# A change to a kernel

A Trainium2 kernel in raw Bass. Each change is traced through the code before it is run; then its result is given, and at the end why.

## The inputs

From the reference program:

~~~python
D_MODEL = 1024
BATCH = 1
SEQ = 512
DEPTH = 1
N_HEADS = 16
HEAD_DIM = 64
N_KV = 4
HPG = N_HEADS // N_KV
ATTN_DIM = N_HEADS * HEAD_DIM
KV_DIM = N_KV * HEAD_DIM
CMP_BLOCK = 32
CMP_STRIDE = 16
CMP_HIDDEN = 256
SEL_BLOCK = 64
N_SEL = 16
WINDOW = 512
Q_BLOCK = 128
FORCE_BONUS = 1e4
LRU_WIDTH = 1024
LRU_BLOCKS = 16
LRU_BW = LRU_WIDTH // LRU_BLOCKS
CONV_W = 4
LRU_C = 8.0
D_FF = -(-8 * D_MODEL // 768) * 256
IN_DIM = ATTN_DIM + 6 * KV_DIM + 3 * N_HEADS + 2 * LRU_WIDTH + 2 * D_MODEL
EPS = 1e-6
DEPTH_2 = 2
GRID_W = 64
ROPE_THETA = 10000.0
NEG_INF = -1e30
N_GROUPS = 4
GROUP_WIDTH = D_MODEL // N_GROUPS
MIX_WIDTH = N_GROUPS * GROUP_WIDTH
D_FF_2 = 256 * ((8 * D_MODEL // 3 + 255) // 256)
NA_HEAD_DIM = 64
NA_HEADS = GROUP_WIDTH // NA_HEAD_DIM
NA_KH = 8
NA_KW = 16
MLA_HEADS = 4
MLA_V = GROUP_WIDTH // MLA_HEADS
MLA_NOPE = 64
MLA_ROPE = 32
MLA_Q_RANK = D_MODEL // 4
MLA_KV_RANK = D_MODEL // 8
DIFF_HEADS = 4
DIFF_V = GROUP_WIDTH // DIFF_HEADS
def setup_inputs(seed=0):
    out = dict(first_inputs(seed))
    for name, value in second_inputs(seed + 1).items():
        if name != "x":
            out[name + "_2"] = value
    return out
def setup_inputs(seed=0):
    import zlib
    import numpy as np
    out = dict(_drawn_inputs(seed))
    spreads = {}
    factors = {'norm1_g': 4.44,
     'q_norm_g': 8.0,
     'k_norm_g': 8.0,
     'cmp_pos_k': 8.0,
     'cmp_b1_k': 8.0,
     'cmp_b2_k': 8.0,
     'cmp_b1_v': 6.263,
     'cmp_b2_v': 3.48,
     'lru_ba': 8.0,
     'lru_bi': 8.0,
     'norm2_g': 3.509,
     'na_q_norm_2': 4.889,
     'na_k_norm_2': 4.862,
     'mla_q_lat_norm_2': 4.467,
     'mla_q_norm_2': 5.121,
     'mla_k_norm_2': 4.423,
     'diff_q_norm_2': 5.297,
     'diff_k_norm_2': 7.058,
     'diff_subln_2': 2.979,
     'gqa_q_norm_2': 6.218,
     'gqa_k_norm_2': 5.61,
     'ffn2_norm_2': 2.892,
     't5_bias_2': 3.555,
     'na_rpb_2': 4.652}
    for name, (base, spread) in spreads.items():
        noise = np.random.default_rng([zlib.crc32(name.encode()), seed]).standard_normal(out[name].shape)
        drawn = base * np.exp(spread * noise) if base else spread * noise
        out[name] = __import__('jax').numpy.asarray(drawn.astype(out[name].dtype))
    for name, factor in factors.items():
        out[name] = (out[name] * factor).astype(out[name].dtype)
    return out
~~~

## The kernel

This version passes the check below. Parts that the changes do not touch are left out, as marked.

~~~python
from contextlib import ExitStack
import math
import numpy as np
import concourse.bass as bass
from concourse import mybir
F32 = mybir.dt.float32
F32R = mybir.dt.float32r
ACT = mybir.ActivationFunctionType
ALU = mybir.AluOpType
AX = mybir.AxisListType
P = 128
T = 512
TB = T // P
D = 1024
KC = D // P
F = 2816
FC = F // P
EPS = 1e-6
RING = 4
AHEAD = 3
UNIT = KC * P
NH, NG, HPG, HD = 16, 4, 4, 64
ATT = NH * HD
KV = NG * HD
CMP_L, CMP_S, CMP_H = 32, 16, 256
NCMP = T // CMP_S - 1
LRU = 1024
O_KV = ATT
O_GATE = O_KV + 6 * KV
O_LRUX = O_GATE + 3 * NH
O_LRUG = O_LRUX + LRU
O_MERGE = O_LRUG + LRU
# ... lines 33 to 48 left out
        self.sem, self.total, self.base = sem, 0, 0
# ... lines 50 to 59 left out
    rows, at = {}, [0, 0]
# ... lines 61 to 161 left out
def plan_weights(k, w):
    plan = []
    def unit(*loads):
        plan.append(list(loads))
    def block(m, kc0, kc, col, cols):
        unit((lambda s: s[:, 0:kc * cols].rearrange("p (c m) -> p c m", c=kc), m[:, kc0:kc0 + kc, col:col + cols]))
    def halves(m, col_a, col_b):
        def view(h):
            return lambda s: s.rearrange("p (c m) -> p c m", c=KC)[:, :, 64 * h:64 * h + 64]
        unit((view(0), m[:, :, col_a:col_a + 64]), (view(1), m[:, :, col_b:col_b + 64]))
    def ffn(gate, up, down):
        plan.append((rows_by_chunk(gate), rows_by_chunk(up)))
# ... lines 174 to 188 left out
    for name in ("cmp_w1_k", "cmp_w1_v"):
        w1 = w[name][0].rearrange("l d f -> (l d) f").rearrange("(j p) f -> p j f", p=P)
        for j in range(0, 16, 4):
            unit((lambda s: s.rearrange("p (j f) -> p j f", j=4), w1[:, j:j + 4, :]))
# ... lines 193 to 219 left out
        for c in (4, 5):
            block(m2, 0, KC, O_C + c * P, P)
        block(m2, 0, KC, O_D + 384, P)
        block(rows_by_chunk(w["mla_w_uq_2"][l]), 0, 2, 0, 4 * MD)
        block(rows_by_chunk(w["mla_w_ukv_2"][l]), 0, 1, 0, 4 * P)
        wo2 = rows_by_chunk(w["w_out_2"][l])
        for j in range(KC):
            block(wo2, 0, KC, j * P, P)
        ffn(w["ffn2_w_gate_2"][l], w["ffn2_w_up_2"][l], w["ffn2_w_down_2"][l])
    return plan
def plan_landings(k, plan):
    k.landed_need, k.entries, k.load_next = [], list(plan), 0
    landed = [0] * RING
    for entry in plan:
        for loads in ([len(entry)] if isinstance(entry, list) else [1] * (2 * FC)):
            slot = len(k.landed_need) % RING
            landed[slot] += 16 * loads
            k.landed_need.append(landed[slot])
    k.units = len(k.landed_need)
def load_weights(k, upto):
    @k.block.sync
    def _(sp):
        while k.entries and k.load_next < upto:
            entry, n = k.entries.pop(0), k.load_next
# ... lines 244 to 260 stand in the diff
    slot = n % RING
# ... lines 262 to 272 stand in the diff
        act_split(k, act, k.act_next)
        k.act_next += 1
def dve_splits(k, dve, n):
    while k.dve_next <= min(n, k.units - 1):
        dve_split(k, dve, k.dve_next)
        k.dve_next += 1
def products(k, out, slot, kcs, cols, col0, hi, lo, start=True, stop=True, stride=None, before=None):
    mm, stride = k.nc.tensor.matmul, stride or cols
    for kc in range(kcs):
# ... lines 282 to 288 stand in the diff
    return last
def stage(k):
    for s in k.signals:
        s.base = s.total
def handover(k, pe_waits=True):
    k.phase += 1
    n = k.phase
    done = {"tensor": k.pe_finished.sem, "scalar": k.act_finished.sem, "vector": k.dve_finished.sem,
            "gpsimd": k.pool_finished.sem}
# ... lines 298 to 318 left out
def update(k, make, write, written, gain, units=0):
    nc = k.nc
    stage(k)
    n0, per = k.unit, units // KC
# ... lines 323 to 337 left out
    def _(act):
        for j in range(KC):
            act_splits(k, act, n0 + (j + 1) * per - 1 + AHEAD)
# ... lines 341 to 351 left out
    def _(dve):
        def low(j):
            dve.wait_ge(*k.h_hi.at(j + 1))
            nc.vector.scalar_tensor_tensor(out=k.hlo[:, j, :], in0=k.xT[:, j, :], scalar=gain[:, j:j + 1],
                                           in1=k.hhi[:, j, :].bitcast(F32), op0=ALU.mult, op1=ALU.subtract)\
                .then_inc(*k.h_lo.up())
        for j in range(KC):
            dve_splits(k, dve, n0 + (j + 1) * per - 1 + AHEAD)
# ... lines 360 to 366 left out
    k.unit += units
def add_product(k, hi, lo, kcs, scale, ready):
    nc, n0, c0, per = k.nc, k.unit, k.chunk, len(kcs)
    sem, total = ready.all()
    def make(pe, j):
# ... lines 372 to 374 left out
        at = 0
        for u, kc in enumerate(kcs):
            n = n0 + j * per + u
            pe.wait_ge(k.lo_split.sem, n + 1)
            products(k, k.bank[(c0 + j) % 4][:, :], n % RING, kc, P, 0, lambda c, at=at: hi(at + c),
                     lambda c, at=at: lo(at + c), start=u == 0, stop=u == per - 1,
                     before=None if j else lambda c, at=at: input_ready(at + c)).then_inc(k.units_done.sem, 1)
            at += kc
    def write(dve, j):
        dve.wait_ge(k.units_done.sem, n0 + (j + 1) * per)
# ... lines 385 to 388 left out
def ffn(k, scale, gain):
    nc = k.nc
    stage(k)
    with ExitStack() as mem:
        def sb(name, shape, dt=F32):
            return mem.enter_context(nc.sbuf_tensor(k.name(name), shape, dt))
        uhi, ulo = sb("uhi", [P, FC, T], F32R), sb("ulo", [P, FC, T], F32R)
        gate, up, th = sb("gate", [P, 2, T]), sb("up", [P, 2, T]), sb("th", [P, 2, T])
        n0, c0, loops = k.unit, k.chunk, FC // 2
        bank = [k.bank[(c0 + u) % 4] for u in range(4)]
        @k.block.tensor
        def _(pe):
            pe.wait_ge(*k.h_lo.all())
            with pe.Fori(0, loops) as i:
                for u in range(4):
                    pe.wait_ge(k.lo_split.sem, i * 4 + (n0 + u + 1))
                    pe.wait_ge(k.acc_read.sem, i * 4 + (c0 + u - 3))
                    products(k, bank[u][:, :], (n0 + u) % RING, KC, P, 0, lambda c: k.hhi[:, c, :],
                             lambda c: k.hlo[:, c, :]).then_inc(k.units_done.sem, 1)
        @k.block.scalar
        def _(act):
            act_splits(k, act, n0 + AHEAD - 1)
            with act.Fori(0, loops) as i:
                for e in range(2):
                    for u in (2 * e, 2 * e + 1):
                        act_split(k, act, n0 + u + AHEAD, i * 4)
# ... lines 415 to 418 left out
                    nc.scalar.copy(uhi[:, bass.ds(i * 2 + e, 1), :], gate[:, e:e + 1, :])\
# ... lines 420 to 422 left out
        def _(dve):
            dve.wait_ge(*k.rinv_ready.all())
            dve_splits(k, dve, n0 + AHEAD - 1)
            with dve.Fori(0, loops) as i:
                for e in range(2):
                    u = 2 * e
                    dve_split(k, dve, n0 + u + AHEAD, i * 4)
                    dve.wait_ge(k.units_done.sem, i * 4 + (n0 + u + 1))
                    nc.vector.tensor_tensor(gate[:, e, :], bank[u][:, :], k.rinv[:, :], ALU.mult)\
                        .then_inc(k.acc_read.sem, 1)
                    dve_split(k, dve, n0 + u + 1 + AHEAD, i * 4)
                    dve.wait_ge(k.units_done.sem, i * 4 + (n0 + u + 2))
# ... lines 435 to 444 left out
                    nc.vector.tensor_tensor(ulo[:, bass.ds(i * 2 + e, 1), :], gate[:, e:e + 1, :],
                                            uhi[:, bass.ds(i * 2 + e, 1), :].bitcast(F32), ALU.subtract)\
                        .then_inc(*k.u_lo.up(loops))
            k.dve_next += 2 * FC
        k.unit += 2 * FC
# ... lines 450 to 453 left out
def project(k, chunks, into, heads, norms=None):
    nc = k.nc
    stage(k)
    n0, c0 = k.unit, k.chunk
    n = len(chunks)
    bank = lambda c: k.bank[(c0 + c) % 4]
# ... lines 460 to 468 left out
    def _(pe):
        pe.wait_ge(*k.h_lo.all())
        for c in range(n + 1):
            if c < n:
                rows = chunks[c]["rows"]
                pe.wait_ge(k.lo_split.sem, n0 + c + 1)
                if c0 + c >= 4:
                    pe.wait_ge(k.acc_read.sem, c0 + c - 3)
                products(k, bank(c)[0:rows, :], (n0 + c) % RING, KC, rows, 0, lambda j: k.hhi[:, j, :],
                         lambda j: k.hlo[:, j, :]).then_inc(k.units_done.sem, 1)
# ... lines 479 to 499 left out
    def _(act):
        for c in range(n + 1):
            act_splits(k, act, n0 + min(c, n - 1) + AHEAD)
            if c < n:
# ... lines 504 to 511 left out
                if "blocks" in ch:
                    both, hi, _, _ = ch["blocks"]
                    act.wait_ge(*k.both_ready.at(blocked.index(c) + 1))
                    nc.scalar.copy(hi, both).then_inc(*k.dup_hi.up())
# ... lines 516 to 522 left out
            if c == scaled:
# ... lines 524 to 527 left out
                nc.scalar.copy(rhi[0:heads, :], rn[0:heads, :]).then_inc(*k.rn_split.up())
            for i in beside(c):
                if "reorder" in items[i]:
                    act.wait_ge(*k.xn_done.at(i + 1))
                    nc.scalar.copy(*items[i]["reorder"]).then_inc(*k.reordered.up())
    @k.block.vector
    def _(dve):
# ... lines 535 to 546 left out
        def low(c):
            both, hi, lo, _ = chunks[c]["blocks"]
            dve.wait_ge(*k.dup_hi.at(blocked.index(c) + 1))
            nc.vector.tensor_tensor(lo, both, hi.bitcast(F32), ALU.subtract).then_inc(*k.dup_lo.up())
        for c in range(n + 1):
            dve_splits(k, dve, n0 + min(c, n - 1) + AHEAD)
            if c < n:
# ... lines 554 to 558 left out
                dve.wait_ge(k.units_done.sem, n0 + c + 1)
# ... lines 560 to 589 left out
        for e, src in enumerate(chunk["turn"][b:b + 4]):
# ... lines 591 to 594 left out
def copy_tiles(k, act, chunk):
    for b in range(0, len(chunk["turn"]), 4):
# ... lines 597 to 600 left out
        src = k.bank[6 + j % 2][:, :].rearrange("p (e c) -> p e c", e=4)[:, :, 0:width]
        if "heads" in chunk:
            src = src.rearrange("p e (h d) -> p e h d", h=chunk["heads"])
        k.nc.scalar.copy(chunk["tiles"][:, b:b + 4], src).then_inc(k.tiles_copied.sem, 1)
def head_scales(k, rn, rhi, rlo, heads):
# ... lines 606 to 619 left out
    def _(act):
        act.wait_ge(*inverted)
        nc.scalar.copy(rhi[0:heads, :], rn[0:heads, :]).then_inc(*k.rn_split.up())
# ... lines 623 to 628 left out
def normalize(k, items, back, rhi, rlo, heads, tmp=None):
# ... lines 630 to 653 left out
    def _(act):
        for i in range(n):
            it = items[i]
            if "split" in it:
                act.wait_ge(*k.xn_done.at(i + 1))
                nc.scalar.copy(it["split"][0], it["out"]).then_inc(*k.lat_hi.up())
# ... lines 660 to 683 left out
                last = nc.vector.scalar_tensor_tensor(out=part, in0=it["src"][a:b], scalar=it["gain"][a:b],
                                                      in1=k.bank[5 - i % 2][a:b, :], op0=ALU.mult, op1=ALU.mult)
# ... lines 686 to 707 left out
    sb = lambda name, shape: mem.enter_context(nc.sbuf_tensor(k.name(name), shape, F32))
# ... lines 709 to 892 left out
    t, at = k.rows[name]
    return k.vec[:, t, at + row:P]
def first_block(k, w):
    nc = k.nc
    with ExitStack() as block_mem:
        def sb(name, shape, dt=F32, mem=block_mem, side=None):
            return mem.enter_context(nc.sbuf_tensor(k.name(name), shape, dt, side=side))
        with ExitStack() as att_mem:
# ... lines 901 to 907 left out
            q_mem = att_mem.enter_context(ExitStack())
            with ExitStack() as scale_mem:
# ... lines 910 to 913 left out
                with ExitStack() as dup_mem:
                    dhi = [sb(f"dhi{b}", [P, CMP_S, 32, NG], F32R, dup_mem) for b in range(2)]
                    dlo = [sb(f"dlo{b}", [P, CMP_S, 32, NG], F32R, dup_mem) for b in range(2)]
                    with ExitStack() as mem:
                        first_projection(k, mem, otok, kT, vals, gates, dhi, dlo, back, scales)
                        handover(k)
                    with ExitStack() as mem:
# ... lines 921 to 923 left out
                cmp_mem = ExitStack()
# ... lines 925 to 934 left out
            with ExitStack() as mem:
# ... lines 936 to 946 left out
def first_projection(k, mem, otok, kT, vals, gates, dhi, dlo, back, scales):
    nc = k.nc
    sb = lambda name, shape: mem.enter_context(nc.sbuf_tensor(k.name(name), shape, F32))
# ... lines 950 to 962 left out
    for b in range(2):
        for c in range(2):
            chunks.append(dict(rows=P, dest=tmp[:, c, :], turn_rows=(0, P),
                               turn=[tmp[:, c, i * P:(i + 1) * P] for i in range(TB)], heads=2,
                               tiles=vals[b][:, :, 2 * c:2 * c + 2, 0:HD]))
    chunks.append(dict(rows=3 * NH, dest=tmp[0:3 * NH, 0, :], turn_rows=(0, 3 * NH),
# ... lines 969 to 971 left out
def first_norms(k, otok, q, kT, back, scales):
# ... lines 973 to 985 left out
    for c in range(KC):
        halves = [(HD * e, HD * e + HD, q[HD * e:HD * e + HD, (2 * (c // HPG) + e) * HPG + c % HPG, :]) for e in range(2)]
        items.append(dict(norm=c, rows=P, src=raw_queries(otok, c), out=None, parts=halves, gain=gain))
# ... lines 989 to 991 left out
def causal_attention(k, mem, q, kT, vals, gates, otok):
    nc = k.nc
    sb = lambda name, shape: mem.enter_context(nc.sbuf_tensor(k.name(name), shape, F32))
# ... lines 995 to 1001 left out
    for h in range(NH):
        g = h // HPG
        builds.append((8 * h, 8 * (h - 1) - 1 if h >= 2 else -1, bias[:, h % 2, :], dist[:, :],
                       2.0 ** (-8.0 * (h + 1) / NH)))
        for b in range(2):
            groups.append(dict(
# ... lines 1008 to 1012 left out
def turn_split(k, tok, hi, lo):
# ... lines 1014 to 1025 left out
    def _(act):
        for c in range(KC):
            act.wait_ge(*k.side_turned.at(c + 1))
            nc.scalar.copy(hi[:, c, :], k.bank[c % 4][:, :]).then_inc(*k.side_hi.up())
    @k.block.vector
    def _(dve):
        for c in range(KC):
            dve.wait_ge(*k.side_hi.at(c + 1))
            nc.vector.tensor_tensor(lo[:, c, :], k.bank[c % 4][:, :], hi[:, c, :].bitcast(F32), ALU.subtract)\
                .then_inc(*k.side_lo.up())
def spread(ap, n, at=None):
# ... lines 1037 to 1039 left out
def compress(k, w, mem, dhi, dlo, kcmp, vcmp, gates):
    nc = k.nc
    sb = lambda name, shape, dt=F32: mem.enter_context(nc.sbuf_tensor(k.name(name), shape, dt))
    cols = NCMP * NG
    z = [sb(f"z{b}", [P, CMP_H]) for b in range(2)]
    hid = [sb(f"hid{b}", [P, CMP_H]) for b in range(2)]
    hidT, rep = sb("hidT", [P, 2, P]), sb("rep", [P, 2, NG, HPG, 32])
    w2k, w2v, b2v, b1 = sb("w2k", [P, 2, P]), sb("w2v", [P, 2, HD]), sb("b2v", [1, HD]), sb("b1", [1, 2, CMP_H])
    kraw, ksq, kroot = sb("kraw", [P, cols]), sb("ksq", [P, cols]), sb("kroot", [P, cols])
    n0 = k.unit
# ... lines 1050 to 1063 left out
    on_act, on_act_tanh, on_dve, on_dve_end = gelu_steps(
        k, lambda b: z[b][0:cols, :], lambda b: hid[b][0:cols, :], k.gelu_act, k.gelu_dve, lambda b: k.z_ready.at(b + 1))
    @k.block.tensor
    def _(pe):
        def turn(b):
            pe.wait_ge(*k.hid_ready.at(b + 1))
            for f in range(2):
                last = nc.tensor.transpose(k.bank[2 + b][:, f * P:f * P + cols], hid[b][0:cols, f * P:(f + 1) * P],
                                           k.ident[0:cols, 0:cols])
            last.then_inc(*k.hid_turned.up())
        for b in range(2):
            for j in range(16):
                n = n0 + 4 * b + j // 4
                if j % 4 == 0:
                    pe.wait_ge(k.lo_split.sem, n + 1)
# ... lines 1079 to 1085 stand in the diff
                if j % 4 == 3:
                    last.then_inc(k.units_done.sem, 1)
            if b == 0:
                pe.wait_ge(*loaded)
            nc.tensor.matmul(out, k.ones[0:1, 0:cols], b1[0:1, b, :], start=False, stop=True).then_inc(*k.hid_done.up())
        turn(0)
        pe.wait_ge(*k.hidT_ready.at(1))
        for f in range(2):
            last = nc.tensor.matmul(k.bank[4][:, 0:cols], w2k[:, f, :], hidT[:, f, 0:cols], start=f == 0, stop=f == 1)
# ... lines 1095 to 1097 left out
        nc.tensor.matmul(k.bank[5][:, 0:cols], k.mean64[:, :], ksq[:, :], start=True, stop=True)\
# ... lines 1099 to 1108 left out
    def _(act):
        act_splits(k, act, n0 + 3 + AHEAD)
        nc.scalar.activation(gates[:, :, :], gates[:, :, :], ACT.Tanh, scale=0.5).then_inc(*k.gate_tanh.up())
        act_splits(k, act, n0 + 4 + AHEAD)
        on_act(act, 0)
        on_act_tanh(act, 0)
        act_splits(k, act, n0 + 7 + AHEAD)
        act.wait_ge(*k.hid_turned.at(1))
        nc.scalar.copy(hidT[:, :, :], k.bank[2][:, 0:2 * P].rearrange("p (f c) -> p f c", f=2))\
# ... lines 1118 to 1124 left out
        for f in range(2):
            src = k.bank[3][:, f * P:f * P + cols].rearrange("p (n g) -> p g n", g=NG)
            for h in range(HPG):
                last = nc.scalar.copy(rep[:, f, :, h, 0:NCMP], src)
        last.then_inc(*k.rep_ready.up())
        act.wait_ge(*k.cmp_k.at(2))
        nc.scalar.activation(kroot[:, :], k.bank[5][:, 0:cols], ACT.Sqrt, bias=k.eps[:, 0:1])\
            .then_inc(*k.kroot_ready.up())
    @k.block.vector
    def _(dve):
        dve_splits(k, dve, n0 + 3 + AHEAD)
        dve.wait_ge(*k.gate_tanh.at(1))
        nc.vector.tensor_scalar(gates[:, :, :], gates[:, :, :], 0.5, 0.5, ALU.mult, ALU.add)
        dve_splits(k, dve, n0 + 4 + AHEAD)
        for b in range(2):
            if b == 1:
                dve_splits(k, dve, n0 + 7 + AHEAD)
                dve.wait_ge(*k.cmp_k.at(1))
                nc.vector.tensor_scalar(kraw[:, :], k.bank[4][:, 0:cols], vector(k, "cmp_b2_k")[:, 0:1], None, ALU.add)\
                    .then_inc(*k.kraw_ready.up())
            dve.wait_ge(*k.hid_done.at(b + 1))
            nc.vector.tensor_copy(z[b][0:cols, :], k.bank[b][0:cols, 0:CMP_H]).then_inc(*k.z_ready.up())
# ... lines 1147 to 1152 left out
        by_block = lambda t: t[:, 0:cols].rearrange("p (n g) -> p n g", g=NG)
# ... lines 1154 to 1160 left out
    k.unit += 8
def compressed_attention(k, mem, q, kcmp, vcmp, gates, otok, bias, mask):
    nc = k.nc
    sb = lambda name, shape: mem.enter_context(nc.sbuf_tensor(k.name(name), shape, F32))
# ... lines 1165 to 1196 left out
    def _(act):
# ... lines 1198 to 1201 left out
        for t in range(TB):
# ... lines 1203 to 1207 left out
            nc.scalar.copy(pT[:, t % 2, :], k.bank[4 + t % 2][:, :]).then_inc(*k.cp_copied.up())
            act.wait_ge(*k.co_done.at(t + 1))
            for e in range(2):
                last = nc.scalar.copy(otok[:, t, e * T:(e + 1) * T], k.bank[6 + e][:, :])
            last.then_inc(*k.co_copied.up())
    @k.block.vector
    def _(dve):
# ... lines 1215 to 1218 left out
        def subtract_minima(t):
# ... lines 1220 to 1227 left out
            nc.vector.tensor_tensor(st, st, spread(low[:, e, :], 32), ALU.subtract).then_inc(*k.cs_ready.up())
# ... lines 1229 to 1242 left out
def recurrence(k, w, lhi, llo):
    nc = k.nc
    with ExitStack() as mem:
        sb = lambda name, shape, dt=F32: mem.enter_context(nc.sbuf_tensor(k.name(name), shape, dt))
# ... lines 1247 to 1250 left out
        half, sp, e = sb("half", [P, 2, KC]), sb("sp", [P, 7, KC]), sb("sse", [P, KC])
        lam, cw, cb = vector(k, "lru_lambda"), vector(k, "conv_w"), vector(k, "conv_b")
        n0, c0 = k.unit, k.chunk
        bank = lambda c, e: k.bank[(c0 + 2 * c + e) % 4]
# ... lines 1255 to 1269 left out
        def _(pe):
            pe.wait_ge(*k.h_lo.all())
            def unit(c, e):
                n = n0 + 2 * c + e
                pe.wait_ge(k.lo_split.sem, n + 1)
                pe.wait_ge(k.acc_read.sem, c0 + 2 * c + e - 3)
                products(k, bank(c, e)[:, :], n % RING, KC, P, 0, lambda j: k.hhi[:, j, :],
                         lambda j: k.hlo[:, j, :]).then_inc(k.units_done.sem, 1)
# ... lines 1278 to 1286 left out
            for c in range(KC + 1):
                if c < KC:
                    unit(c, 0)
                if c >= 1:
                    gates(c - 1)
                if c < KC:
                    unit(c, 1)
        @k.block.scalar
        def _(act):
            act.wait_ge(*k.sp_ready.at(2))
            nc.scalar.activation(e[:, :], sp[:, 1, :], ACT.Exp, scale=-1.0).then_inc(*k.sp_exp.up())
            for c in range(KC + 1):
# ... lines 1299 to 1319 left out
                if c >= 1:
                    act.wait_ge(*k.lru_out.at(c))
                    nc.scalar.copy(lhi[:, c - 1, :], hv[:, :]).then_inc(*k.side_hi.up())
        @k.block.vector
        def _(dve):
# ... lines 1325 to 1327 left out
            nc.vector.tensor_scalar(sp[:, 0, :], lam[:, 0:KC], -1.0, None, ALU.mult).then_inc(*k.sp_ready.up())
            dve.wait_ge(*k.sp_ready.at(1))
            nc.vector.tensor_tensor(sp[:, 1, :], sp[:, 0, :], lam[:, 0:KC], ALU.max).then_inc(*k.sp_ready.up())
# ... lines 1331 to 1341 left out
            link(nc.vector.scalar_tensor_tensor(out=sp[:, 4, :], in0=sp[:, 4, :], scalar=1.0, in1=sp[:, 2, :],
                                                op0=ALU.add, op1=ALU.mult))
            link(nc.vector.tensor_scalar(sp[:, 0, :], sp[:, 0, :], 0.0, 2.0, ALU.max, ALU.mult))
            nc.vector.scalar_tensor_tensor(out=sp[:, 5, :], in0=sp[:, 4, :], scalar=4.0, in1=sp[:, 0, :], op0=ALU.mult,
                                           op1=ALU.add).then_inc(*k.sp_ready.up())
            dve.wait_ge(*k.sp_ready.at(3))
            nc.vector.tensor_scalar(sp[:, 6, :], sp[:, 5, :], -2.0, None, ALU.mult).then_inc(*k.sp_ready.up())
            link(nc.vector.memset(xb[:, 0:CONV - 1], 0.0))
            for c in range(KC + 1):
                dve_splits(k, dve, n0 + 2 * min(c, KC - 1) + 1 + AHEAD)
                if c < KC:
                    f, x, y = c % 2, xb, xc[:, c % 2, :]
                    dve.wait_ge(k.units_done.sem, n0 + 2 * c + 1)
# ... lines 1355 to 1365 left out
                    dve.wait_ge(k.units_done.sem, n0 + 2 * c + 2)
                    nc.vector.tensor_tensor(gt[:, f, :], bank(c, 1)[:, :], k.rinv[:, :], ALU.mult)\
                        .then_inc(k.acc_read.sem, 1)
                if c >= 1:
# ... lines 1370 to 1385 left out
                    nc.vector.tensor_tensor(llo[:, b, :], hv[:, :], lhi[:, b, :].bitcast(F32), ALU.subtract)\
# ... lines 1387 to 1389 left out
        k.unit += 2 * KC
        k.chunk += 2 * KC
        handover(k)
def merge(k, ahi, alo, lhi, llo):
    nc = k.nc
    with ExitStack() as mem:
        sb = lambda name, shape, dt=F32: mem.enter_context(nc.sbuf_tensor(k.name(name), shape, dt))
        mhi, mlo, g = sb("mhi", [P, KC, T], F32R), sb("mlo", [P, KC, T], F32R), sb("mg", [P, 2, T])
        n0, c0 = k.unit, k.chunk
        sides = [(k.hhi, k.hlo), (k.hhi, k.hlo), (ahi, alo), (lhi, llo)]
        bank = lambda e: k.bank[(c0 + e) % 4]
        @k.block.tensor
        def _(pe):
            for j in range(KC):
                for e, (hi, lo) in enumerate(sides):
                    n = 4 * j + e
                    pe.wait_ge(k.lo_split.sem, n0 + n + 1)
                    pe.wait_ge(k.acc_read.sem, c0 + n - 3)
                    products(k, bank(e)[:, :], (n0 + n) % RING, KC, P, 0, lambda c: hi[:, c, :],
                             lambda c: lo[:, c, :]).then_inc(k.units_done.sem, 1)
        @k.block.scalar
        def _(act):
            for j in range(KC):
                for e in range(2):
                    act_splits(k, act, n0 + 4 * j + e + AHEAD)
                    act.wait_ge(k.acc_read.sem, c0 + 4 * j + e + 1)
                    nc.scalar.activation(g[:, e, :], g[:, e, :], ACT.Tanh, scale=0.5).then_inc(*k.merge_tanh.up())
                act_splits(k, act, n0 + 4 * j + 3 + AHEAD)
                act.wait_ge(*k.merge_sum.at(j + 1))
                nc.scalar.copy(mhi[:, j, :], g[:, 0, :]).then_inc(*k.side_hi.up())
        @k.block.vector
        def _(dve):
            for j in range(KC):
                for e in range(2):
                    dve_splits(k, dve, n0 + 4 * j + e + AHEAD)
                    if j >= 1 and e == 0:
                        dve.wait_ge(*k.side_lo.at(j))
                    dve.wait_ge(k.units_done.sem, n0 + 4 * j + e + 1)
                    nc.vector.tensor_tensor(g[:, e, :], bank(e)[:, :], k.rinv[:, :], ALU.mult)\
                        .then_inc(k.acc_read.sem, 1)
                for e in range(2):
                    dve_splits(k, dve, n0 + 4 * j + 2 + e + AHEAD)
                    dve.wait_ge(k.units_done.sem, n0 + 4 * j + 2 + e + 1)
# ... lines 1433 to 1438 left out
                nc.vector.tensor_tensor(mlo[:, j, :], g[:, 0, :], mhi[:, j, :].bitcast(F32), ALU.subtract)\
                    .then_inc(*k.side_lo.up())
        k.unit += 4 * KC
# ... lines 1442 to 1445 left out
def mix(k, w, l):
    nc = k.nc
    stage(k)
    with ExitStack() as out_mem:
        def sb(name, shape, dt=F32, mem=out_mem, side=None):
            return mem.enter_context(nc.sbuf_tensor(k.name(name), shape, dt, side=side))
        with ExitStack() as qk, ExitStack() as kr_mem:
# ... lines 1453 to 1458 left out
            with ExitStack() as mem:
                msb = lambda name, shape, dt=F32: sb(name, shape, dt, mem)
                raw = msb("raws", [P, 9, T])
# ... lines 1462 to 1485 left out
                with ExitStack() as vm:
# ... lines 1487 to 1490 left out
                    def near(c):
                        moves = []
                        for cb in range(4):
                            start = min(max(16 * cb - 8, 0), GRID - 32)
                            moves.append((gat[:, c, 2 * cb:2 * cb + 2, :].rearrange("p h (r j) -> p (h r) j", j=32),
# ... lines 1496 to 1499 left out
                    chunks = [dict(rows=P, dest=raw[:, c, :], norm=c) for c in range(2)]
                    chunks += [dict(rows=P, dest=kA[:, c, :], norm=2 + c) for c in range(2)]
                    chunks += [dict(rows=P, dest=raw[:, 6 + c, :], norm=11 + c) for c in range(3)]
                    chunks += [dict(rows=P, dest=raw[:, 2 + c, :], norm=4 + c) for c in range(2)]
                    chunks += [dict(rows=P, dest=kC[:, c, :], norm=6 + c) for c in range(2)]
                    chunks += [dict(rows=P, dest=raw[:, 4 + c, :], norm=8 + c) for c in range(2)]
# ... lines 1506 to 1509 left out
                    for c in range(2):
                        by_tile = qA[:, c, :].rearrange("p (b r j) -> p r b j", b=4, r=ROWS)[:, 7::-1, 3::-1, 15::-1]
                        items.append(dict(norm=c, rows=P, src=raw[:, c, :], out=raw[:, c, :], gain=gain[:, 0:1],
                                          reorder=(by_tile, raw[:, c, :].rearrange("p (r b j) -> p r b j", b=4, r=ROWS))))
                    items += [dict(norm=2 + c, rows=P, src=kA[:, c, :], out=kA[:, c, :], gain=one("na_k_norm_2"))
                              for c in range(2)]
                    items += [dict(norm=4 + c, rows=P, src=raw[:, 2 + c, :], out=qC[:, c, T - 1::-1], gain=gain[:, 1:2])
# ... lines 1517 to 1521 left out
                with ExitStack() as tm:
# ... lines 1523 to 1525 left out
                    items = [dict(norm=11 + c, rows=P, src=raw[:, 6 + c, :], out=raw[:, 6 + c, :],
                                  gain=vector(k, *lat[c])[:, 0:1], split=(k.hhi[:, c, :], k.hlo[:, c, :]))
                             for c in range(3)]
                    items += [dict(norm=8 + c, rows=P, src=raw[:, 4 + c, :], out=qD[:, c, T - 1::-1], gain=gain[:, 2:3],
# ... lines 1530 to 1539 left out
            with ExitStack() as mem:
# ... lines 1541 to 1544 left out
        update(k, *add_product(k, lambda c: yhi[:, c, :], lambda c: ylo[:, c, :], [KC], 1.0, k.side_lo),
               vector(k, "ffn2_norm_2", KC * l), units=KC)
        handover(k, pe_waits=False)
def mixers(k, mem, l, near, latent, diff, shared, lam, ytok):
    nc = k.nc
    (qA, kA, vA), (qB, kB, vB), (qC, kC, vC), (qD, kD, vD) = near, latent, diff, shared
    bias = mem.enter_context(nc.sbuf_tensor(k.name("nabias"), [P, 4, 3, 256], F32))
    t5, wide, mask = bias_views(k, ytok)
    slot = [[k.hhi[:, 4 * s + i, :] for i in range(4)] for s in range(2)]
    apart = [[t[:, i, :] for i in range(4)] for t in (qB, kB)]
    user = list(range(0, 32, 4)) + list(range(32, 80, 8))
    ends = user[1:] + [80]
    load_weights(k, k.unit + RING)
    stage(k)
    @k.block.sync
    def _(sp):
        for done in (k.pe_finished, k.act_finished, k.dve_finished, k.pool_finished):
            sp.wait_ge(done.sem, k.phase)
        sp.wait_ge(k.tables_out, 32)
        sp.dma_start(mask, k.consts["namask"]).then_inc(*k.offsets_landed.up(by=16))
        for a in range(8):
            src = bass.AP(k.na_dram.tensor, (l * 60 + a) * 64, [[1, 16], [15 * 64, 4], [1, T]])
            sp.dma_start(wide[16 * a:16 * a + 16, :, :, :].rearrange("p h r j -> p h (r j)"), src)\
                .then_inc(*k.offsets_landed.up(by=16))
    loaded = k.offsets_landed.all()
# ... lines 1570 to 1579 left out
    ready, landed = {user[h]: k.latent_split.at(h + 1) for h in range(4)}, {}
    @k.block.sync
    def _(sp):
        def stack(u, tile, moves):
            for r, rows, src in moves:
                sp.dma_start(slot[u % 2][tile][r:r + rows].bitcast(F32), src).then_inc(k.stacked[u % 2], 16)
                k.slot_loads[u % 2] += 16
        for u in range(4, 14):
            part, v = (0, u - 4) if u < 8 else (1, u - 8) if u < 12 else (2, u - 12)
            sp.wait_ge(*k.parted.at((1 + v // 2) if u < 8 else (3 + v // 2) if u < 12 else 6))
            sp.wait_ge(*k.qk_done.at(ends[u - 2]))
# ... lines 1591 to 1607 left out
            landed[u] = ready[user[u]] = (k.stacked[u % 2], k.slot_loads[u % 2])
    def splits(dve, t):
        def latent_head(h):
            hi, lo, khi, klo = (x[0:MD] for x in slot[h % 2])
# ... lines 1612 to 1614 left out
            nc.vector.tensor_tensor(lo, qB[0:MD, h, :], hi.bitcast(F32), ALU.subtract)
            nc.vector.tensor_tensor(klo, kB[0:MD, h, :], khi.bitcast(F32), ALU.subtract).then_inc(*k.latent_split.up())
        def part(pairs):
# ... lines 1618 to 1621 left out
            for src, hi, lo in pairs:
                last = nc.vector.tensor_tensor(lo.bitcast(F32R), src, hi, ALU.subtract)
# ... lines 1624 to 1633 left out
        if t in (20, 28):
            c = (t - 20) // 8
            for u in (4 + 2 * c, 5 + 2 * c):
                dve.wait_ge(*landed[u])
            part([(qC[:, c, :], *apart[c][0:2]), (kC[:, c, :], *apart[c][2:4])])
        if t == 43:
            for u in (8, 9):
                dve.wait_ge(*landed[u])
            part([(qD[:, j, :], *apart[0][2 * j:2 * j + 2]) for j in range(2)])
        if t == 50:
            for u in (10, 11):
                dve.wait_ge(*landed[u])
            part([(kD[:, :], *apart[1][0:2])])
    groups = []
    for h in range(4):
        qhi, qlo, khi, klo = (x[0:MD] for x in slot[h % 2])
        groups.append(dict(steps=[dict(pairs=[(q[:, u * P:(u + 1) * P], key) for q, key in
# ... lines 1651 to 1653 left out
    for h in range(4):
        heads = []
        for u in range(TB):
            cb = 3 - u
            start = min(max(16 * cb - 8, 0), GRID - 32)
            keys = [slot[h % 2][i].rearrange("p (r j) -> p r j", j=GRID)[:, :, start:start + 32] for i in (1, 2)]
            heads.append(dict(pairs=[(slot[h % 2][0][:, u * P:(u + 1) * P], key) for key in keys], width=256,
                              bias=bias[:, h, {0: 0, 3: 2}.get(cb, 1), :],
                              values=[vA[:, 2 * cb + e, h, :] for e in range(2)]))
        groups.append(dict(steps=heads, out=ytok[:, :, h * 64:h * 64 + 64], add=False, factor=None))
    for h in range(4):
        for m in range(2):
            q, key = slot[h % 2][2 * m:2 * m + 2]
            groups.append(dict(steps=[dict(pairs=[(q[:, u * P:(u + 1) * P], key)], width=T,
# ... lines 1668 to 1671 left out
    for v in range(2):
        for j in range(2):
            h, keys = 2 * v + j, slot[v][2:4]
            groups.append(dict(steps=[dict(pairs=[(slot[v][j][:, u * P:(u + 1) * P], key) for key in keys], width=T,
# ... lines 1676 to 1680 left out
def diff_lambda(k, lam, l):
# ... lines 1682 to 1696 left out
    def _(dve):
        dve.wait_ge(*done)
        nc.vector.tensor_tensor(s(4), s(3), s(2), ALU.subtract).then_inc(*k.lam_dot.up())
# ... lines 1700 to 1711 left out
def latent_heads(k, w, l, kr, qB, kB, vB, gain):
    nc = k.nc
    with ExitStack() as mem:
        sb = lambda name, shape, dt=F32: mem.enter_context(nc.sbuf_tensor(k.name(name), shape, dt))
# ... lines 1716 to 1720 left out
        n0, c0 = k.unit, k.chunk
        bank = lambda c: k.bank[(c0 + c) % 4]
# ... lines 1723 to 1737 left out
        def _(pe):
            pe.wait_ge(*k.lat_lo.all())
            for e, (kcs, cols, first) in enumerate(((2, MD, 0), (1, P, 2))):
                pe.wait_ge(k.lo_split.sem, n0 + e + 1)
                for h in range(4):
                    pe.wait_ge(k.acc_read.sem, c0 + 4 * e + h - 3)
                    products(k, bank(h)[0:cols, :], (n0 + e) % RING, kcs, cols, h * cols,
                             lambda c: k.hhi[:, first + c, :], lambda c: k.hlo[:, first + c, :], stride=4 * cols)\
                        .then_inc(*k.lat_done.up())
            pe.drain().then_inc(k.units_done.sem, 2)
# ... lines 1748 to 1755 left out
        def _(act):
# ... lines 1757 to 1763 left out
            act_splits(k, act, n0 + 1 + AHEAD)
# ... lines 1765 to 1767 left out
        def _(dve):
# ... lines 1769 to 1778 left out
            dve_splits(k, dve, n0 + 1 + AHEAD)
        k.unit += 2
# ... lines 1781 to 1792 left out
def group_norms(k, l, ytok, yhi, ylo):
    nc = k.nc
    stage(k)
    with ExitStack() as mem:
        sb = lambda name, shape: mem.enter_context(nc.sbuf_tensor(k.name(name), shape, F32))
# ... lines 1798 to 1803 left out
        def _(act):
# ... lines 1805 to 1811 left out
            for c in range(KC):
# ... lines 1813 to 1821 left out
                nc.scalar.copy(yhi[:, c, :], yf[:, c % 2, :]).then_inc(*k.side_hi.up())
        @k.block.vector
        def _(dve):
# ... lines 1825 to 1844 left out
            for c in range(KC):
                dve.wait_ge(*k.side_hi.at(c + 1))
                nc.vector.tensor_tensor(ylo[:, c, :], yf[:, c % 2, :], yhi[:, c, :].bitcast(F32), ALU.subtract)\
# ... lines 1848 to 1876 left out
def store_x(k, out):
    nc = k.nc
    handover(k)
    load_weights(k, k.units)
    with ExitStack() as mem:
        xtok = mem.enter_context(nc.sbuf_tensor("xout", [P, TB, D], F32))
# ... lines 1883 to 1893 left out
        def _(act):
            for i in range(2 * TB):
                act.wait_ge(*k.x_turned.at(i + 1))
                nc.scalar.copy(xtok[:, i // 2, (i % 2) * T:(i % 2 + 1) * T], k.bank[i % 4][:, :])\
                    .then_inc(*k.x_copied.up())
        @k.block.sync
        def _(sp):
            for b in range(TB):
                sp.wait_ge(*k.x_copied.at(2 * b + 2))
                sp.dma_start(out[0, b * P:(b + 1) * P, :], xtok[:, b, :]).then_inc(k.x_stored, 16)
            sp.wait_ge(k.x_stored, 16 * TB)
SIGNALS = """hi_split lo_split units_done acc_read pe_finished act_finished dve_finished pool_finished x_new x_turned x_copied h_hi
# ... lines 1906 to 1913 left out
def build(nc, w, consts, out):
    with ExitStack() as ctx:
        sb = lambda n, shape, dt=F32: ctx.enter_context(nc.sbuf_tensor(n, shape, dt))
        sem = lambda n: ctx.enter_context(nc.semaphore(n))
# ... lines 1918 to 1920 left out
        (k.hi_split, k.lo_split, k.units_done, k.acc_read, k.pe_finished, k.act_finished, k.dve_finished,
# ... lines 1922 to 1926 left out
         k.o_read, k.o_added, k.factor_used, k.low_done, k.scale_ready, k.bias_ready, k.hid_done, k.hid_turned, k.hidT_ready, k.rep_zero, k.rep_ready, k.cmp_zero,
         k.gate_tanh, k.z_ready, k.hid_ready, k.gelu_act, k.gelu_dve, k.gelu_link, k.cmp_k, k.cmp_v,
         k.kraw_ready, k.ksq_ready, k.kroot_ready, k.kinv_ready, k.cs_done, k.cs_biased, k.cs_ready, k.cexp_done,
         k.cp_ready, k.cp_turned, k.cp_copied, k.co_done, k.co_copied, k.cs_link, k.side_turned, k.side_hi, k.side_lo,
         k.wg_zero, k.xc_ready, k.lru_gates, k.lru_tanh, k.lru_exp, k.lru_root, k.lru_out, k.lru_link, k.sp_ready, k.sp_exp,
         k.merge_tanh, k.merge_sum, k.parted, k.part_hi, k.latent_split, k.offsets_landed, k.y_sq, k.y_sums, k.y_ms, k.y_root, k.y_link, k.y_normed, k.yf_ready, k.lam_dot,
         k.lam_exp) = k.signals
        k.unit = k.chunk = k.act_next = k.dve_next = k.phase = k.turns = k.copies = k.names = 0
        def name(n):
            k.names += 1
            return f"{n}_{k.names}"
        k.name = name
        k.raw_landed = [sem(f"raw_landed{i}") for i in range(RING)]
        k.stacked, k.slot_loads = [sem(f"stacked{i}") for i in range(2)], [0, 0]
        k.x_landed, k.vec_landed, k.tables_out, k.x_stored = (sem(n) for n in ("x_landed", "vec_landed", "tables_out",
                                                                               "x_stored"))
# ... lines 1943 to 1950 stand in the diff
        k.t5_dram, k.na_dram = nc.dram_tensor("t5_by_distance", [4, 1024], F32).ap(), \
            nc.dram_tensor("na_by_offset", [LAYERS * 60 + 1, 64], F32).ap()
        k.block = ctx.enter_context(nc.Block())
        k.plan = plan_weights(k, w)
        k.rows, _ = vector_rows()
        with ExitStack() as mem:
            k.vecrows = mem.enter_context(nc.sbuf_tensor("vecrows", [P, 2, P], F32))
            k.t5 = mem.enter_context(nc.sbuf_tensor("t5", [BUCKETS, 4], F32))
            k.onehot = mem.enter_context(nc.sbuf_tensor("onehot", [BUCKETS, 1024], F32))
            k.t5row = mem.enter_context(nc.sbuf_tensor("t5row", [4, 1024], F32))
            rpb = mem.enter_context(nc.sbuf_tensor("rpb", [LAYERS * 60, 31], F32))
            pad = mem.enter_context(nc.sbuf_tensor("rpbpad", [LAYERS * 60 + 1, 64], F32))
            xtok = mem.enter_context(nc.sbuf_tensor("xtok", [P, TB, D], F32))
# ... lines 1964 to 1973 left out
def load_tables(k, w, rpb, pad, xtok):
# ... lines 1975 to 1981 left out
    for n, (t, at) in k.rows.items():
        src = w[n]
        flat = src.rearrange(" ".join("abcd"[:len(src.shape)]) + " -> (" + " ".join("abcd"[:len(src.shape)]) + ")")
        total = flat.shape[0]
        if n in REPEATED:
            size = REPEATED[n]
            rows = total // size
            loads.append((k.vecrows[at:at + rows, t, :].rearrange("r (a b) -> r a b", b=size),
                          bass.AP(src.tensor, src.offset, [[size, rows], [0, P // size], [1, size]])))
        elif n in PARTIAL:
            size = PARTIAL[n]
            rows = total // size
            loads.append((k.vecrows[at:at + rows, t, 0:size], bass.AP(src.tensor, src.offset, [[size, rows], [1, size]])))
        else:
            rows = total // P
            loads.append((k.vecrows[at:at + rows, t, :], bass.AP(src.tensor, src.offset, [[P, rows], [1, P]])))
    for tile, n in ((k.ident, "ident"), (k.ones, "ones"), (k.mean64, "mean64"), (k.onehot, "onehot")):
        loads.append((tile[:, :], k.consts[n]))
    loads.append((k.t5[:, :], w["t5_bias_2"]))
    loads.append((rpb[:, :], w["na_rpb_2"].rearrange("l h a b -> (l h a) b")))
# ... lines 2002 to 2005 left out
        for dst, src in loads[0::2]:
            act.dma_start(dst, src).then_inc(k.vec_landed, 16)
    @k.block.sync
    def _(sp):
        for b in range(TB):
            sp.dma_start(xtok[:, b, :], w["x"][0, b * P:(b + 1) * P, :]).then_inc(k.x_landed, 16)
        sp.wait_ge(*k.vec_zeroed.at(1))
        for dst, src in loads[1::2]:
            sp.dma_start(dst, src).then_inc(k.vec_landed, 16)
# ... lines 2015 to 2046 left out
~~~

## The check

Each version is built for the chip and then run in the instruction-level simulator with its race detector on. The run must end, and the outputs must be finite and agree with the reference within bounds. A version can fail by a data race, a semaphore race, a deadlock, NaN or inf, wrong values, a read of memory that it has not written, or a refusal by the build. The simulator fills memory that was never written with NaN and refuses most reads of bytes that still belong to an earlier tile.

## Change 1, to the kernel above

~~~diff
--- before.py
+++ after.py
@@ -244,17 +244,17 @@
             if isinstance(entry, list):
                 slot = n % RING
                 if n >= RING:
-                    sp.wait_ge(k.lo_split.sem, n - RING + 1)
+                    sp.wait_ge(k.units_done.sem, n - RING + 1)
                 for view, src in entry:
-                    sp.dma_start(view(k.raw[:, slot, :]), src).then_inc(k.raw_landed[slot], 16)
+                    sp.dma_start(view(k.raw[slot][:, :]), src).then_inc(k.raw_landed[slot], 16)
                 k.load_next += 1
                 continue
             with sp.Fori(0, FC // 2) as i:
                 for u in range(RING):
                     slot = (n + u) % RING
-                    sp.wait_ge(k.lo_split.sem, i * RING + (n + u - RING + 1))
+                    sp.wait_ge(k.units_done.sem, i * RING + (n + u - RING + 1))
                     src = entry[u % 2][:, :, bass.ds(i * (2 * P) + (u // 2) * P, P)]
-                    sp.dma_start(k.raw[:, slot, :].rearrange("p (c m) -> p c m", c=KC), src)\
+                    sp.dma_start(k.raw[slot][:, :].rearrange("p (c m) -> p c m", c=KC), src)\
                       .then_inc(k.raw_landed[slot], 16)
             k.load_next += 2 * FC
 def act_split(k, act, n, shift=0):
@@ -262,11 +262,12 @@
     act.wait_ge(k.raw_landed[slot], shift * 4 + k.landed_need[n])
     if n >= RING:
         act.wait_ge(k.units_done.sem, shift + (n - RING + 1))
-    k.nc.scalar.copy(k.whi[:, slot, :], k.raw[:, slot, :]).then_inc(k.hi_split.sem, 1)
+    k.nc.scalar.copy(k.whi[:, slot, :], k.raw[slot][:, :]).then_inc(k.hi_split.sem, 1)
 def dve_split(k, dve, n, shift=0):
     slot = n % RING
     dve.wait_ge(k.hi_split.sem, shift + (n + 1))
-    k.nc.vector.tensor_tensor(k.wlo[:, slot, :], k.raw[:, slot, :], k.whi[:, slot, :].bitcast(F32), ALU.subtract)\
+    k.nc.vector.tensor_tensor(k.wlo[slot][:, :], k.raw[slot][:, :], k.whi[:, slot, :].bitcast(F32),
+                              ALU.subtract)\
         .then_inc(k.lo_split.sem, 1)
 def act_splits(k, act, n):
     while k.act_next <= min(n, k.units - 1):
@@ -282,7 +283,7 @@
         if before is not None:
             before(kc)
         a = kc * stride + col0
-        whi, wlo = k.whi[:, slot, a:a + cols], k.wlo[:, slot, a:a + cols]
+        whi, wlo = k.whi[:, slot, a:a + cols], k.wlo[slot][:, a:a + cols]
         mm(out, whi, hi(kc), start=start and kc == 0, stop=False)
         mm(out, wlo, hi(kc), start=False, stop=False)
         last = mm(out, whi, lo(kc), start=False, stop=stop and kc == kcs - 1)
@@ -1079,7 +1080,7 @@
                 v = 2 * j // CMP_S
                 tokens = lambda t: t[:, j, v:v + NCMP, :].rearrange("p n g -> p (n g)")
                 at, slot = (j % 4) * CMP_H, n % RING
-                out, whi, wlo = k.bank[b][0:cols, 0:CMP_H], k.whi[:, slot, at:at + CMP_H], k.wlo[:, slot, at:at + CMP_H]
+                out, whi, wlo = k.bank[b][0:cols, 0:CMP_H], k.whi[:, slot, at:at + CMP_H], k.wlo[slot][:, at:at + CMP_H]
                 nc.tensor.matmul(out, tokens(dhi[b]), whi, start=j == 0, stop=False)
                 nc.tensor.matmul(out, tokens(dhi[b]), wlo, start=False, stop=False)
                 last = nc.tensor.matmul(out, tokens(dlo[b]), whi, start=False, stop=False)
@@ -1943,8 +1944,11 @@
         k.bank = [ctx.enter_context(nc.psum_tensor(f"bank{i}", [P, T], F32)) for i in range(8)]
         k.xT = sb("xT", [P, KC, T])
         k.hhi, k.hlo = sb("hhi", [P, KC, T], F32R), sb("hlo", [P, KC, T], F32R)
-        k.raw = sb("raw", [P, RING, UNIT])
-        k.whi, k.wlo = sb("whi", [P, RING, UNIT], F32R), sb("wlo", [P, RING, UNIT], F32R)
+        k.whi, k.raw, k.wlo = sb("whi", [P, RING, UNIT], F32R), [], []
+        for u in range(RING):
+            with ExitStack() as landing:
+                k.raw.append(landing.enter_context(nc.sbuf_tensor(f"raw{u}", [P, UNIT], F32)))
+            k.wlo.append(sb(f"wlo{u}", [P, UNIT], F32R))
         k.rinv, k.std, k.sq = sb("rinv", [P, T]), sb("std", [P, T]), sb("sq", [P, 2, T])
         k.ident, k.ones, k.mean64 = sb("ident", [P, P]), sb("ones", [P, P]), sb("mean64", [P, P])
         k.vec, k.eps = sb("vec", [P, 2, P]), sb("eps", [P, 1])
~~~

### Trace

**Step 1. The hunks in diff order.**
- `load_weights`: the wait before a weight load moves from `k.lo_split.sem` to `k.units_done.sem`, with the same number, in both the plain and `Fori` branches. The destination becomes `k.raw[slot][:, :]`.
- `act_split`: it reads `k.raw[slot]`; its waits are unchanged.
- `dve_split`: it reads `k.raw[slot]` and writes `k.wlo[slot]`.
- `products` and the tensor part of `compress`: they read `k.wlo[slot]`.
- `build`: `whi` is allocated first. For each `u`, `raw{u}` `[P, 1024]` F32 is allocated and released, then `wlo{u}` `[P, 1024]` F32R is allocated. PSUM, the operand shapes and increments are unchanged.

**Step 2. Where do the tiles lie?** `with ExitStack() as landing` closes before `k.wlo.append(sb(f"wlo{u}", ...))`. Both tiles take 1024 × 4 = 4096 bytes per partition. If the allocator returns the bytes just freed, `raw0` and `wlo0` coincide exactly, and `raw1` begins after `wlo0`, which `ctx` keeps. Four slots take 16 KiB instead of 32 KiB, so the total falls by 16 KiB and no space sum is needed. Because `wlo{u}` stays allocated to the end of `build`, later phase tiles cannot take those bytes. The remaining question is whether every use tolerates raw and low parts sharing one place.

**Step 3. One slot's life, n = 0.** No wait applies, as n < RING. The DMA writes `raw0` and adds 16 per load to `raw_landed[0]`. ACT waits `k.landed_need[0]`, copies `raw0` to `whi[:, 0, :]`, and increments `hi_split` to 1. DVE waits `hi_split >= 1`, so ACT has completed its read, then writes `wlo0`. It increments `lo_split` to 1, and PE waits `lo_split >= 1` before `products`. No ACT read of `raw0` can follow DVE's overwrite, because each unit is copied only once by `k.act_next`.

**Step 4. Is the in-place subtraction itself sound?** `tensor_tensor(k.wlo[slot], k.raw[slot], k.whi...)` has output and `in0` at the same start, with the same unit step and count. The Trainium skill's warning about overlapping operands concerns the 2x_2P mode, where a second port runs half-way ahead. "VectorE: DVE Perf Modes" states that `tensor_tensor` cannot enter that mode, and fp32 `tensor_tensor` runs at 1×. Even then, exact coincidence means each element is read before its own address is written. All operands start at partition 0, in SBUF. The value is the same raw − hi as before, with the same F32R output. This part is numerically unchanged.

**Step 5. The second load of slot 0, n = 4.** With the old wait, `lo_split >= 1`, the DMA would overwrite `wlo0` while PE was reading it. The new wait is `units_done >= 4 - 4 + 1 = 1`. That increment rides on `last` in `products`, the third matmul of the final `kc`, after every matmul that reads `wlo`. The Trainium skill's tensor page says matmuls complete in program order, so all reads of unit 0 are finished. ACT's read and DVE's write precede it through `hi_split`, `lo_split` and PE's wait. The hazard created by sharing is closed by the line `sp.wait_ge(k.units_done.sem, n - RING + 1)`.

**Step 6. Do all producers of `units_done` count units in order?** `project`, `ffn`, `recurrence`, `merge` and `add_product` add 1 after each `products`. `compress` adds 1 when `j % 4 == 3`, on the `tokens(dlo[b])` matmul, after the `wlo` matmul of that j. For its unit n0, reads are j = 0..3 with `at` 0, 256, 512, 768; all fit in 1024 columns. `latent_heads` adds 2 on a `pe.drain()` after both units. Unit n0+4 may load at `units_done >= n0+1`, hence after the drain. Units n0+2 and n0+3 need n0−1 and n0. All printed increments are on PE, so no rival engine can meet these waits with another meaning.

**Step 7. The `Fori` branch.** There are 11 trips of 4 units. At i = 0, u = 0 the wait is n−3; at i = 5, u = 2 it is 20 + n − 1; at i = 10, u = 3 it is 40 + n. The last is unit n+43, whose slot predecessor is n+39, finished when the count is n+40. The expression agrees. The slots `(n + u) % RING` are Python constants across a trip, so indexing a Python list is valid; of the DMA's two operands only `src` uses `i`.

**Step 8. Can the later loads stall the pipeline for ever?** Take unit m. ACT's split of m already waited `units_done >= m-3`; the DMA for m now waits the same value. For the ffn, ACT at u = 0, i = 0 splits n0+3, needing `units_done >= n0`. PE reaches that without unit n0+3. DVE splits n0+3 before reading unit n0's bank, while PE's unit n0 needs only `h_lo` from before the loop, `lo_split >= n0+1` and an older `acc_read`. At i = 5, both sides carry +20. At i = 10, u = 3, unit n0+46 needs n0+43, i.e. units through n0+42. None of these needs the unit being loaded. The load loses lookahead but introduces no cycle between ACT, DVE and PE.

**Step 9. Does the sync queue block something PE needs?** In `mixers`, `load_weights(k, k.unit + RING)` stops at n = unit+3, which waits `units_done >= unit`. Those units precede the phase, so the later table and stack DMAs can issue. In `store_x`, the remaining loads wait at most `k.units - 4`, below the count all PE units reach. Other call sites, if any are left out, could stand ahead of `compress`'s `loaded`. Even a bound of n0+8 there would wait only for n0+4, which the b = 0 loop gives before `pe.wait_ge(*loaded)`. A larger bound somewhere unseen would matter, and nothing printed shows one.

**Step 10. The landing semaphores.** A slot's second load starts after unit n−4 is finished, hence after ACT's wait on its landing count passed. Two loads of a `halves` unit both count toward 32, and ACT waits for their total. No increments from two units of one slot are simultaneously in flight.

**Step 11. Ownership and never-written bytes.** ACT and DVE read `raw[slot]` after a landing under that name. PE reads `wlo[slot]` after DVE writes under that name. For units with fewer columns, such as `project` with 48 rows or the latent blocks, DVE subtracts the full 1024 columns. After slot reuse, the unloaded tail now holds an old low part rather than an old raw value; it is finite, and `products` reads only `a:a + cols` inside the loaded part. Could the tail be refused as another tile's data? DVE wrote it as `wlo{u}`, while ACT reads it through `raw{u}`. The loaded size is `kc * cols`: 2 × 4·MD, with MD = 96, gives 768; 1 × 512 gives 512. These partial units therefore do make ACT read bytes last written under the low tile's name. The handles cover identical addresses, and the printed code does not settle how the ownership check treats a released handle that is still in use. This is the remaining exposure, not a numeric fault.

**Step 12. Weighing.** No printed path lacks ordering, the in-place operation is exact, and the wait graph has no new cycle in the printed code. The riskiest new access is the DMA into bytes PE reads as `wlo[slot]`, closed by the `units_done` wait. The residual risks are the alias reads of step 11 and unseen load bounds. The forecast is a pass.

Verdict before the run: it passes the check (chance of passing: 77 in 100).

### Result

The version read memory that it had not written, or went out of bounds.

~~~text
RuntimeError: Attempt to read data for sbuf tensor raw0 (id: 10) accessed memory that's potentially conflicting with
  - wlo0 (line 1917, 
~~~

## Trying a fix

Step 11 named this exposure: a read through the released handle `raw0` (id 10) touches bytes that `wlo0` owns. Line 1917 is the `sb` lambda that allocates `wlo0`; the message is cut after it. The repair tried here keeps the shared bytes but gives each slot one owner, viewed at both dtypes.

~~~diff
--- before.py
+++ after.py
@@ -1947,7 +1947,6 @@
         k.whi, k.raw, k.wlo = sb("whi", [P, RING, UNIT], F32R), [], []
         for u in range(RING):
-            with ExitStack() as landing:
-                k.raw.append(landing.enter_context(nc.sbuf_tensor(f"raw{u}", [P, UNIT], F32)))
             k.wlo.append(sb(f"wlo{u}", [P, UNIT], F32R))
+            k.raw.append(k.wlo[u][:, :].bitcast(F32))
         k.rinv, k.std, k.sq = sb("rinv", [P, T]), sb("std", [P, T]), sb("sq", [P, 2, T])
         k.ident, k.ones, k.mean64 = sb("ident", [P, P]), sb("ones", [P, P]), sb("mean64", [P, P])
~~~

The DMA, ACT and DVE now reach each slot through views of `wlo{u}`, so no released tile is read, and the four slots still take 16 KiB. `bitcast(F32)` on an F32R tile already serves as a DMA destination in `mixers`. The `units_done` waits keep the order. The remaining risk is a left-out `load_weights` bound that makes the sync queue wait for units behind its own later loads, a deadlock that the first fault may have hidden. Chance of passing: 80 in 100.

The patched version was refused by the build.

~~~text
DOES NOT COMPILE: [INTERNAL_ERROR] [NCC_INLA001] Unhandled exception with message: === BIR verification failed ===
Reason: Instruction output is consumed by FP32r matmult I-339 but is not rounded to FP32r
Instruction: I-11269
Opcode: DMACopy
Instruction Source: (DMACopy: I-11269)Source Kernel "kernel:"File "kernel.py",line 249
Output index: 0
Argument AP:
Access Pattern: [[1024,128],[128,8],[1,64]]
Offset: 0
Memory Location: {wlo0}@SB<0,82048>(128x4096)#Internal DebugInfo: <wlo0||[128, 1024]>
[cut]
~~~

### A second try, on top of the first

The first try cured the ownership fault, but its patch fell short: the build now refuses the shared tile. I-11269, the DMA at line 249, writes `wlo0` as F32; its pattern of 8 runs of 64 is a `halves` load. I-339 is an FP32r matmul that reads the same location. The verifier rejects that write although `dve_split` subtracts over all 1024 columns in between. The message is cut after this. Two handles fail the ownership check and an F32R reader fails the rounding rule, so a shared slot has to be one F32 tile with F32 readers. Both readers, in `products` and `compress`, must change, and the other operand is viewed as F32. The bias matmul in `compress` already adds an F32 product to an F32R group.

~~~diff
--- before.py
+++ after.py
@@ -286,5 +286,5 @@
         whi, wlo = k.whi[:, slot, a:a + cols], k.wlo[slot][:, a:a + cols]
         mm(out, whi, hi(kc), start=start and kc == 0, stop=False)
-        mm(out, wlo, hi(kc), start=False, stop=False)
+        mm(out, wlo, hi(kc).bitcast(F32), start=False, stop=False)
         last = mm(out, whi, lo(kc), start=False, stop=stop and kc == kcs - 1)
     return last
@@ -1083,5 +1083,5 @@
                 out, whi, wlo = k.bank[b][0:cols, 0:CMP_H], k.whi[:, slot, at:at + CMP_H], k.wlo[slot][:, at:at + CMP_H]
                 nc.tensor.matmul(out, tokens(dhi[b]), whi, start=j == 0, stop=False)
-                nc.tensor.matmul(out, tokens(dhi[b]), wlo, start=False, stop=False)
+                nc.tensor.matmul(out, tokens(dhi[b]).bitcast(F32), wlo, start=False, stop=False)
                 last = nc.tensor.matmul(out, tokens(dlo[b]), whi, start=False, stop=False)
                 if j % 4 == 3:
@@ -1947,6 +1947,6 @@
         k.whi, k.raw, k.wlo = sb("whi", [P, RING, UNIT], F32R), [], []
         for u in range(RING):
-            k.wlo.append(sb(f"wlo{u}", [P, UNIT], F32R))
-            k.raw.append(k.wlo[u][:, :].bitcast(F32))
+            k.wlo.append(sb(f"wlo{u}", [P, UNIT]))
+            k.raw.append(k.wlo[u])
         k.rinv, k.std, k.sq = sb("rinv", [P, T]), sb("std", [P, T]), sb("sq", [P, 2, T])
         k.ident, k.ones, k.mean64 = sb("ident", [P, P]), sb("ones", [P, P]), sb("mean64", [P, P])
~~~

No FP32r matmul reads the landing bytes any more, and each slot still has one owner and one 4096-byte place. The low-part products keep their values to F32 precision, their order and their accumulate flags. Risks are the bitcast of the rearranged `tokens` view, an unseen rule on mixed groups in `products`, and a left-out load bound that could stall the sync queue on `units_done`, which no run has yet reached. A pass is more likely than not. Chance of passing: 73 in 100.

The patched version passed the check.

The pass shows that one owner per slot satisfies the ownership check and that no left-out load bound deadlocks in the simulator; it was not run on a chip. "The first try cured the ownership fault" was not shown when it was written: the build refused that version, so the result shows no simulator run of it. Nor do the two refusals prove that a shared slot "has to be one F32 tile with F32 readers"; they rule out only the two forms tried. The patch removes the ownership conflict that the check refused and keeps the shared bytes and the waits. Apart from the dtype of the low-part matmuls, the program does the same as the change, so the patch satisfies the check rather than curing a fault of order or address. It gives up FP32r for the `wlo` matmul in `products` and `compress`. "which no run has yet reached" is unsupported: the first message does not say how far the simulation got. Neither reader's hunk was run alone.

## Why change 1 failed

The rule of the check decides the case: it refuses most reads under one name of bytes that count as another tile's, and waits do not change that. Which read was refused is not printed. Likely it is the ACT copy of a narrow unit, which reads all 1024 columns. Before the change, `raw` was a separate tile that stayed allocated, so the `lo_split` wait sufficed for landing.

The build's message gives a second rule, which among the versions shown only the first patch was refused for: the output of an instruction such as this weight load, if an FP32r matmul consumes it, has to be rounded to FP32r; the stacking DMAs in `mixers`, from tile to tile through `bitcast(F32)`, were not refused. The change itself kept the landing and the low part as two locations, so the weight load wrote no location that such a matmul read by name.

On a chip, the printed waits order DMA, ACT, DVE and PE, the subtraction is exactly in place, and `products` reads only `a:a + cols`. So only the checker objects to the change; not run.

The trace in hindsight. Step 11 reached the place and then let it go. It found that narrow units "make ACT read bytes last written under the low tile's name", but closed with "the printed code does not settle how the ownership check treats a released handle". The stated check refuses "most reads of bytes that still belong to an earlier tile", and its own 768 and 512 columns out of 1024 showed a likely case. The `project` chunk with 48 rows, which step 11 also names, uses only 8 × 48 = 384.

Step 12 then ranked this as a residual risk, reasoning from order and values, where the fault was one of ownership. Step 2 asked whether every use "tolerates" one shared place, yet steps 3 to 5 tested only ordering and arithmetic, never the name under which bytes were last written.

The counts in steps 5, 7, 8 and 9 hold, and the patched version passed with those same `units_done` waits and the same in-place subtraction.

To carry over. When a change releases a tile, allocates another in its bytes and goes on using the released handle, treat every later read through the released handle as liable to refusal, above all one that reads columns last written under the other name, because correct waits do not satisfy the simulator's ownership check. When the two are merged into one tile, check also that every writer of it suits the dtype in which its matmuls read it.
